# A change to a kernel

A Trainium2 kernel in raw Bass for eight cores. Each change is traced through the code before it is run; then its result is given, and at the end why.

## The inputs

From the reference program:

~~~python
D_MODEL = 1024
BATCH = 8
SEQ = 4096
DEPTH = 1
DEC_BATCH = 128
DEC_SEQ = 1
PAST_LEN = 16384
N_META = 16
MIX_WIDTH = D_MODEL
ATTN_WIDTH = MIX_WIDTH // 2
POOL_WIDTH = MIX_WIDTH - ATTN_WIDTH
HEAD_DIM = 64
N_HEADS = ATTN_WIDTH // HEAD_DIM
N_KV_HEADS = max(1, N_HEADS // 4)
GQA_GROUP = N_HEADS // N_KV_HEADS
WINDOW = 128
BLOCK = 128
SM_SCALE = HEAD_DIM ** -0.5
POOL_WINDOWS = (2, 4, 8, 16)
N_POOL_GROUPS = len(POOL_WINDOWS)
POOL_GROUP_WIDTH = POOL_WIDTH // N_POOL_GROUPS
POOL_STATE = max(POOL_WINDOWS) - 1
D_FF = ((8 * D_MODEL // 3 + 127) // 128) * 128
CONV_WIDTH = 3
CONV_STATE = CONV_WIDTH - 1
QKV_WIDTH = (N_HEADS + 2 * N_KV_HEADS) * HEAD_DIM
IN_WIDTH = QKV_WIDTH + POOL_WIDTH
RMS_EPS = 1e-6
F32 = jnp.float32
def setup_inputs(seed: int = 0) -> dict:
    key = jax.random.key(seed)
    ks = jax.random.split(key, 24)
    def nrm(k, shape, scale):
        return jax.random.normal(k, shape, F32) * scale
    def gain(k, shape):
        return 1.0 + nrm(k, shape, 0.05)
    return {
        'x_prompt': nrm(ks[0], (BATCH, SEQ, D_MODEL), 1.0),
        'x_sample': nrm(ks[1], (DEC_BATCH, DEC_SEQ, D_MODEL), 1.0),
        'cache_k': nrm(ks[2], (DEPTH, DEC_BATCH, WINDOW, N_KV_HEADS, HEAD_DIM), 1.0),
        'cache_v': nrm(ks[3], (DEPTH, DEC_BATCH, WINDOW, N_KV_HEADS, HEAD_DIM), 1.0),
        'state_pool': nrm(ks[4], (DEPTH, DEC_BATCH, POOL_STATE, POOL_WIDTH), 1.0),
        'state_conv': nrm(ks[5], (DEPTH, DEC_BATCH, CONV_STATE, 2 * D_FF), 1.0),
        'meta': nrm(ks[6], (N_META, D_MODEL), 1.0),
        'w_in': nrm(ks[7], (DEPTH, D_MODEL, IN_WIDTH), D_MODEL ** -0.5),
        'b_in': nrm(ks[8], (DEPTH, IN_WIDTH), 0.02),
        'sinks': nrm(ks[9], (DEPTH, N_HEADS), 1.0),
        'w_pool': nrm(ks[10], (DEPTH, N_POOL_GROUPS, POOL_GROUP_WIDTH, POOL_GROUP_WIDTH), POOL_GROUP_WIDTH ** -0.5),
        'pool_scale': 1.0 + nrm(ks[11], (DEPTH, POOL_WIDTH), 0.1),
        'g_attn_out': gain(ks[12], (DEPTH, ATTN_WIDTH)),
        'g_pool_out': gain(ks[13], (DEPTH, POOL_WIDTH)),
        'w_o': nrm(ks[14], (DEPTH, MIX_WIDTH, D_MODEL), MIX_WIDTH ** -0.5),
        'g_pre_mix': gain(ks[15], (DEPTH, D_MODEL)),
        'g_post_mix': gain(ks[16], (DEPTH, D_MODEL)),
        'g_pre_ffn': gain(ks[17], (DEPTH, D_MODEL)),
        'g_post_ffn': gain(ks[18], (DEPTH, D_MODEL)),
        'w_up': nrm(ks[19], (DEPTH, D_MODEL, 2 * D_FF), D_MODEL ** -0.5),
        'conv_w': nrm(ks[20], (DEPTH, CONV_WIDTH, 2 * D_FF), CONV_WIDTH ** -0.5),
        'conv_b': nrm(ks[21], (DEPTH, 2 * D_FF), 0.02),
        'w_down': nrm(ks[22], (DEPTH, D_FF, D_MODEL), D_FF ** -0.5),
    }
~~~

## The kernel

This version passes the check below. Parts that the changes do not touch are left out, as marked.

~~~python
import contextlib
import numpy as np
import concourse.bass as bass
import concourse.mybir as mybir
from concourse.bass_utils import run_bass_kernel_spmd
F32 = mybir.dt.float32
BF16 = mybir.dt.bfloat16
AF = mybir.ActivationFunctionType
ALU = mybir.AluOpType
AX = mybir.AxisListType
D = 1024
NIN = 1280
DFF = 2816
# ... lines 14 to 25 left out
class Banks:
    def __init__(self):
        self.freed_by = {}
    def claim(self, bank, sem, value):
        before = self.freed_by.get(bank)
        self.freed_by[bank] = (sem, value)
        return before
def build_program():
# ... lines 34 to 78 left out
    with contextlib.ExitStack() as top:
        t = Names()
        s = Names()
        def sb(stack, name, shape, dtype):
            return stack.enter_context(nc.sbuf_tensor(name, list(shape), dtype))
        def ring(stack, name, shape, dtype, n):
            return [sb(stack, "%s%d" % (name, i), shape, dtype) for i in range(n)]
        def sem(name):
            return top.enter_context(nc.semaphore(name))
        t.ps = top.enter_context(nc.psum_tensor("ps", [128, 8, 512], F32))
# ... lines 89 to 92 left out
        t.stat = ring(top, "stat", [128, 8], F32, 8)
        W_up01 = sb(top, "W_up01", [128, 24576], BF16)
        W_in = sb(top, "W_in", [128, 8 * NIN], BF16)
        t.W_up = [W_up01[:, 0:12288].rearrange("p (c h n) -> p c h n", c=8, h=2),
                  W_up01[:, 12288:24576].rearrange("p (c h n) -> p c h n", c=8, h=2),
                  W_in[:].rearrange("p (c h n) -> p c h n", c=8, h=2)]
        t.W_in = W_in[:].rearrange("p (c n) -> p c n", c=8)
        xT1 = sb(top, "xT1", [128, 8, 512], BF16)
        t.x1nT = xT1
        t.z = ring(top, "z", [128, D], F32, 2)
        t.ytmp = t.z
        b0 = sb(top, "block0", [128, 1024], F32)
        t.g_pre_ffn_bc = b0
        t.q0T = b0[:, 0:256].bitcast(BF16).rearrange("p (i n) -> p i n", i=4)
        t.dd0 = b0[:, 256:512].bitcast(BF16).rearrange("p (g n) -> p g n", g=4)
        t.U0 = b0[:, 512:640].rearrange("p (g n) -> p g n", g=4)
        t.A0 = b0[:, 640:768].rearrange("p (g n) -> p g n", g=4)
        t.sel = b0[:, 768:896].rearrange("p (r g b) -> p r g b", r=2, g=4)
        t.q0z = b0[:, 896:1024].rearrange("p (h b) -> p h b", h=8)
        early = W_up01[:].bitcast(F32)
        t.stage = [early[:, i * 1280:(i + 1) * 1280] for i in range(4)]
        t.Kc = early[:, 5120:7168].rearrange("p (b c) -> p b c", b=NS)
        t.Vc = early[:, 7168:9216].rearrange("p (b c) -> p b c", b=NS)
        t.KT = early[:, 9216:11264]
        t.spl = early[:, 11264:12288].rearrange("p (r c) -> p r c", r=2)
        s.bar = sem("bar")
        s.dve = sem("dve_step")
        s.pl = sem("pool_step")
        s.out = sem("d_out")
        s.out_p = sem("d_out_pool")
        s.a_xb = sem("a_xb")
        s.a_xT = sem("a_xT")
        s.a_tr = sem("a_tr")
# ... lines 126 to 131 stand in the diff
        s.probs = sem("probs")
        s.qk = sem("qk")
        s.pt0_sb = sem("pt0_sb")
        s.pt1_sb = sem("pt1_sb")
        s.pt_tr = sem("pt_tr")
        s.attn = sem("attn")
        s.pv = sem("pv")
        s.dd0 = sem("dd0")
        s.dd = sem("dd")
        s.wpool = sem("wpool")
        s.mix_p = sem("mix_p")
        s.pool_mm = sem("pool_mm")
        s.mix_a = sem("mix_a")
        s.mixT = sem("mixT")
        s.g_tr = sem("g_tr")
        s.wo_ready = sem("wo_ready")
        s.z = sem("z")
        s.wo_mm = sem("wo_mm")
        s.d_kc = sem("d_kc")
        s.kt_sb = sem("kt_sb")
        s.kt_tr = sem("kt_tr")
        s.q0z = sem("q0z")
        s.qk0 = sem("qk0")
        s.s_sb = sem("s_sb")
        s.s_mm = sem("s_mm")
        s.s_all = sem("s_all")
        s.d_spl = sem("d_spl")
        s.s_norm = sem("s_norm")
        s.s_pt = sem("s_pt")
        s.d_vc = sem("d_vc")
        s.s_ot = sem("s_ot")
        s.s_out = sem("s_out")
# ... lines 164 to 244 left out
        with contextlib.ExitStack() as s1:
# ... lines 246 to 253 left out
            t.b_v = sb(s1, "b_v", [128, 128], F32)
            t.b_k = sb(s1, "b_k", [128, 128], F32)
            t.g_post_mix_bc = sb(s1, "g_post_mix_bc", [128, D], F32)
            t.B = sb(s1, "B", [128, 8, 256], BF16)
            t.cinv = sb(s1, "cinv", [128, 4, 16], F32)
            t.ssq = ring(s1, "ssq", [128, 4], F32, 6)
            t.x = ring(s1, "x", [128, D], F32, 4)
            t.xb = ring(s1, "xb", [128, D], BF16, 2)
            t.xT = [sb(s1, "xT0", [128, 8, 512], BF16), xT1]
            t.qT = ring(s1, "qT", [128, 4, 512], BF16, 2)
            t.kT = ring(s1, "kT", [128, 640], BF16, 2)
            t.uT = sb(s1, "uT", [128, 4, HAL + 512], F32)
            t.win = ring(s1, "win", [128, HAL + 512], F32, 3)
            t.win_tmp = sb(s1, "win_tmp", [128, HAL + 512], F32)
            t.dd = ring(s1, "dd", [128, 4, 512], BF16, 2)
            t.v = ring(s1, "v", [128, 128], BF16, 12)
            t.kv_out = sb(s1, "kv_out", [128, 256], F32)
            t.mx = ring(s1, "mx", [128, 8], F32, 2)
            t.nm = ring(s1, "nm", [128, 8], F32, 2)
            t.den = ring(s1, "den", [128, 8], F32, 2)
            t.sd = ring(s1, "sd", [128, 8], F32, 2)
            t.es = ring(s1, "es", [128, 8], F32, 2)
            t.rd = ring(s1, "rd", [128, 8], F32, 2)
            t.P = ring(s1, "P", [128, 4, 256], BF16, 2)
            t.PT = ring(s1, "PT", [128, 8, 128], BF16, 2)
            t.attn = ring(s1, "attn_sb", [128, 512], F32, 2)
            t.mix_in = ring(s1, "mix_in", [128, D], BF16, 2)
# ... lines 281 to 312 left out
            st.ring = {}
# ... lines 314 to 323 left out
        with contextlib.ExitStack() as s2:
# ... lines 325 to 329 left out
            t.ssq2 = ring(s2, "ssq_f", [128, 4], F32, 8)
# ... lines 331 to 345 left out
            ffn_dve(nc.vector, t, s, st)
            ffn_pool(nc.gpsimd, d, t, s, st)
            ffn_sp(nc.sync, d, t, s, st)
            nc.sync.wait_ge(s.out, 16 * st.out)
            nc.gpsimd.wait_ge(s.out_p, 16 * st.out_p)
    return nc
def stage_end(nc, s, st, n):
    nc.sync.wait_ge(s.out, 16 * st.out)
    nc.sync.wait_ge(s.out_p, 16 * st.out_p)
    nc.tensor.drain().then_inc(s.bar, 1)
    nc.scalar.drain().then_inc(s.bar, 1)
    nc.vector.drain().then_inc(s.bar, 1)
    nc.sync.drain().then_inc(s.bar, 1)
    nc.scalar.wait_ge(s.bar, 4 * n)
    nc.vector.wait_ge(s.bar, 4 * n)
    nc.gpsimd.wait_ge(s.bar, 4 * n)
    nc.sync.wait_ge(s.bar, 4 * n)
def bank(t, i):
    return t.ps[:, i, :]
def bank_bf(t, i):
    return t.ps[:, i, :].bitcast(BF16).rearrange("p (c t) -> p c t", c=8)
def mean_sq(e, t, s, st, out, in_, n, done):
    e.tensor_scalar(out=out, in0=in_, scalar1=1.0 / n, scalar2=EPS, op0=ALU.mult, op1=ALU.add).then_inc(done, 1)
ORD = list(range(1, 13)) + [0] + list(range(13, 33))
POS = {B: p for p, B in enumerate(ORD)}
NSLOT = len(ORD)
FIRST_CHUNKS = ("k", "q0", "q1", "q2", "q3", "u3", "u2", "u1", "u0")
CHUNKS = ("k", "q0", "q1", "u3", "u2", "u1", "u0", "q2", "q3")
PARTS = ((("k",), ("q0",), ("q1",)), (("u3",), ("u2",), ("u1",)), (("u0",), ("v1",), ("q2",)), (("q3",), ("v2", "v3"), ("v4",)))
GROUP_ORDER = (3, 2, 1, 0)
TRB, PTB, PVB = 0, 5, 6
PTBS = (PTB, TRB)
# ... lines 378 to 388 stand in the diff
    B = ORD[p]
    if B == 0 or super_of(B) == 8:
        return None, None
    return super_of(B) + 1, (B - 1) % 4
def norm_of_slot(p):
    B = ORD[p]
    return B + 8 if 0 < B <= 28 else None
def norm_after_slot(p):
    for n in range(p + 1, NSLOT):
        if norm_of_slot(n) is not None:
            return norm_of_slot(n) if norm_of_slot(p) is not None or p < 0 else None
    return None
def heads(half, j):
    return (4 * j + 2 * half, 4 * j + 2 * half + 1)
def ring_bank(st, key, sem, value):
    return take_bank(st, key, RING[len(st.ring) % 3], sem, value)
def take_bank(st, key, bk, sem, value):
    st.ring[key] = bk
    return bk, st.banks.claim(bk, sem, value)
def parts_of(p):
    sn, bi = next_super(p)
    return (sn, ((), (), ())) if sn is None else (sn, PARTS[bi])
def mix_pe(pe, t, s, st):
    claim = st.banks.claim
    def wait_bank(before):
        if before:
            pe.wait_ge(before[0], before[1])
    def a_tr(a):
        pe.wait_ge(s.a_xb, a + 1)
        wait_bank(claim(TRB, s.a_xT, a + 1))
        for c in range(8):
            ins = pe.transpose(out=bank_bf(t, TRB)[:, c, :], in_=t.xb[a % 2][:, c * 128:(c + 1) * 128], identity=t.ident_b[:])
        ins.then_inc(s.a_tr, 1)
    def project(sn, name, bk=None):
        c0 = {"k": 512}.get(name) if name == "k" else 128 * int(name[1]) + (768 if name[0] == "u" else 0)
        n = chunk_no(sn, name)
        pe.wait_ge(s.a_xT, 4 * sn + 1)
        bk, before = ring_bank(st, (sn, name), s.g_ev, n + 1) if bk is None else take_bank(st, (sn, name), bk, s.g_ev, n + 1)
        wait_bank(before)
        for c in range(8):
            ins = pe.matmul(out=bank(t, bk), lhsT=t.W_in[:, c, c0:c0 + 128], rhs=t.xT[sn % 2][:, c, :], start=(c == 0), stop=(c == 7))
        ins.then_inc(s.g_mm, 1)
    def values(B, bk=None):
        sn, bi = super_of(B), (B - 1) % 4
        pe.wait_ge(s.a_xT, B + 1)
        if bi == 2 and B > 4:
# ... lines 435 to 441 stand in the diff
        for c in range(8):
            ins = pe.matmul(out=bank(t, bk)[:, v0:v0 + c1 - c0], lhsT=t.xT[sn % 2][:, c, bi * 128:(bi + 1) * 128], rhs=t.W_in[:, c, c0:c1],
                            start=(c == 0), stop=(c == 7))
        ins.then_inc(s.v_mm, 1)
    def qk(p, half):
        B = ORD[p]
        if B > 0:
            sn, bi = super_of(B), (B - 1) % 4
            pe.wait_ge(s.g_ev, chunk_no(sn, ("q1", "q3")[half]) + 1)
            pe.wait_ge(s.k_halo, sn)
        if p == 0:
            pe.wait_ge(s.d_bias, 16)
        k0 = 240 if B == 0 else 0
        for g in range(2):
            wait_bank(claim(QKB[g], s.probs, 8 * p + 4 * half + 2 * g + 2))
            h = heads(half, g)[0]
            pe.matmul(out=bank(t, QKB[g]).rearrange("p (i k) -> p i k", i=2)[:, :, k0:256], lhsT=t.ident_b[:],
                      rhs=t.B[:, h:h + 2, k0:256], start=True, stop=False)
        for i in range(2):
            for g in range(2):
                gs = slice(64 * g, 64 * g + 64)
                ch = 2 * half + i
                if B == 0:
                    ins = pe.matmul(out=bank(t, QKB[g])[:, i * 256 + 240:i * 256 + 256], lhsT=t.q0T[gs, ch, :], rhs=t.k0m[gs, :],
                                    start=False, stop=(i == 1))
                else:
                    ins = pe.matmul(out=bank(t, QKB[g])[:, i * 256:(i + 1) * 256], lhsT=t.qT[sn % 2][gs, ch, bi * 128:(bi + 1) * 128],
                                    rhs=t.kT[sn % 2][gs, bi * 128:bi * 128 + 256], start=False, stop=(i == 1))
        ins.then_inc(s.qk, 1)
    def pt(p, half):
        pe.wait_ge(s.probs, 8 * p + 4 * half + 4)
        wait_bank(claim(PTBS[half], s.pt0_sb if half == 0 else s.pt1_sb, p + 1))
# ... lines 474 to 477 left out
    def pv(p):
        B = ORD[p]
        if B > 0:
            pe.wait_ge(s.v_sb, B)
        pe.wait_ge(s.pt0_sb, p + 1)
        pe.wait_ge(s.pt1_sb, p + 1)
        wait_bank(claim(PVB, s.attn, p + 1))
        for half in range(2):
            for n in range(4):
                h = heads(half, n // 2)[n % 2]
                for kb in (1,) if B == 0 else (0, 1):
                    v = t.v0 if B == 0 or B + kb == 1 else t.v[(B - 1 + kb) % 12]
                    ins = pe.matmul(out=bank(t, PVB)[:, h * 64:(h + 1) * 64], lhsT=t.PT[half][:, 2 * n + kb, :],
                                    rhs=v[:, (h // 4) * 64:(h // 4 + 1) * 64], start=(kb == 0 or B == 0), stop=(kb == 1))
        ins.then_inc(s.pv, 1)
    def pool_mm(p):
        B = ORD[p]
        if B == 0:
            pe.wait_ge(s.dd0, 5)
            dd = t.dd0
        else:
            pe.wait_ge(s.dd, 4 * super_of(B))
            dd = t.dd[super_of(B) % 2][:, :, ((B - 1) % 4) * 128:((B - 1) % 4 + 1) * 128]
        if p == 0:
            pe.wait_ge(s.wpool, 1)
        wait_bank(claim(PVB, s.mix_p, p + 1))
        for g in range(4):
            ins = pe.matmul(out=bank(t, PVB)[:, g * 128:(g + 1) * 128], lhsT=dd[:, g, :], rhs=t.W_pool[:, g, :], start=True, stop=True)
        ins.then_inc(s.pool_mm, 1)
    def e_tr(p):
        pe.wait_ge(s.mix_a, p + 1)
        pe.wait_ge(s.mix_p, p + 1)
        wait_bank(claim(PVB, s.mixT, p + 1))
        for c in range(8):
            ins = pe.transpose(out=bank_bf(t, PVB)[:, c, :], in_=t.mix_in[p % 2][:, c * 128:(c + 1) * 128], identity=t.ident_b[:])
        ins.then_inc(s.g_tr, 1)
    def wo(p, half):
        if half == 0:
# ... lines 516 to 522 stand in the diff
                            start=(c == 0), stop=(c == 7))
        ins.then_inc(s.wo_mm, 1)
    def sample(p):
        k = p - 1
        if 0 <= k < 4:
            pe.wait_ge(s.d_kc, 16)
            wait_bank(claim(TRB, s.kt_sb, k + 1))
            for i in range(4):
                ins = pe.transpose(out=bank(t, TRB)[:, i * 128:(i + 1) * 128], in_=t.Kc[:, 4 * k + i, :], identity=t.ident_f[:])
            ins.then_inc(s.kt_tr, 1)
        elif k == 4:
            pe.wait_ge(s.kt_sb, 4)
            pe.wait_ge(s.q0z, 8)
            pe.wait_ge(s.qk0, 1)
            wait_bank(claim(TRB, s.s_sb, 2))
            for b in range(NS):
                pe.matmul(out=bank(t, TRB)[:, 0:128].rearrange("p (h b) -> p h b", b=NS)[:, :, b], lhsT=t.KT[:, b * 128:(b + 1) * 128],
                          rhs=t.q0z[:, :, b], start=True, stop=True)
            pe.matmul(out=bank(t, TRB)[:, 128:129], lhsT=t.qk0[:], rhs=t.ones[:], start=True, stop=True).then_inc(s.s_mm, 1)
        elif k == 5:
            pe.wait_ge(s.s_sb, 2)
            wait_bank(claim(TRB, s.s_all, 1))
            pe.transpose(out=bank(t, TRB)[:, 0:128], in_=t.St[:], identity=t.ident_f[:]).then_inc(s.s_mm, 1)
        elif k == 6:
            pe.wait_ge(s.d_spl, 48)
            wait_bank(claim(TRB, s.dd0, 5))
            for g in range(4):
                for r in range(2):
                    ins = pe.matmul(out=bank(t, TRB)[:, g * NS:(g + 1) * NS], lhsT=t.spl[0:120, r, g * 128:(g + 1) * 128],
                                    rhs=t.sel[0:120, r, g, :], start=(r == 0), stop=(r == 1))
            ins.then_inc(s.s_mm, 1)
        elif k == 7:
# ... lines 555 to 581 left out
    claim(PTB, s.cw_sb, 1)
    for i in range(4):
        ins = pe.transpose(out=bank(t, PTB)[:, i * 44:(i + 1) * 44], in_=t.cw_in[0:44, i, :], identity=t.ident_f[0:44, 0:44])
# ... lines 585 to 598 left out
    for i, c0 in enumerate((512, 0, 128, 256)):
        for c in range(8):
            ins = pe.matmul(out=bank(t, 4)[:, i * 128:(i + 1) * 128], lhsT=t.W_in[:, c, c0:c0 + 128], rhs=x0[:, c, :],
# ... lines 602 to 608 left out
    claim(PTB, s.z0, 1)
    for c in range(8):
        ins = pe.matmul(out=bank(t, PTB)[:, 0:256], lhsT=x0[:, c, :], rhs=t.W_in[:, c, 512:768], start=(c == 0), stop=(c == 7))
# ... lines 612 to 629 left out
    for B in range(1, 5):
# ... lines 631 to 633 left out
    for p in range(NSLOT):
        sn, parts = parts_of(p)
        def part(i):
            for x in parts[i]:
                if x[0] == "v":
                    values(4 * (sn - 1) + int(x[1]), PARTB[i])
                else:
                    project(sn, x, PARTB[i])
        pt(p, 0)
        part(0)
        pt(p, 1)
        if p > 0:
            wo(p - 1, 0)
        pv(p)
        sample(p)
        if p + 1 < NSLOT:
            qk(p + 1, 1)
        pool_mm(p)
        if p > 0:
            wo(p - 1, 1)
        part(1)
        if norm_of_slot(p) is not None:
            a_tr(norm_of_slot(p))
        part(2)
        if p + 2 < NSLOT:
            qk(p + 2, 0)
        e_tr(p)
    wo(NSLOT - 1, 0)
    wo(NSLOT - 1, 1)
def mix_act(act, d, t, s, st):
# ... lines 664 to 668 left out
    def evacuate(sn, name):
        n = chunk_no(sn, name)
        ps = bank(t, st.ring[(sn, name)])
# ... lines 672 to 681 left out
        act.activation(out=out, in_=ps, func=AF.Identity, bias=bias, scale=scale).then_inc(s.g_ev, 1)
    def exps(p, half, js):
        B = ORD[p]
# ... lines 685 to 712 left out
    def f_sq_pool(p):
        act.wait_ge(s.pool_mm, p + 1)
        act.activation(out=t.mix_in[p % 2][:, 512:1024], in_=bank(t, PVB), func=AF.Square,
                       accum_out=t.ssq[2 + p % 2][:, 1:2]).then_inc(s.f_sq, 1)
    def mix_in_pool(p):
        act.wait_ge(s.f_rstd, p + 1)
        act.activation(out=t.mix_in[p % 2][:, 512:1024], in_=bank(t, PVB), func=AF.Copy,
                       scale=t.stat[2 + p % 2][:, 3:4]).then_inc(s.mix_p, 1)
    def g_sq(p, half):
# ... lines 722 to 727 left out
        act.activation(out=t.z[p % 2][:, half * 512:(half + 1) * 512], in_=bank(t, st.ring[("wo", p, half)]), func=AF.Square,
# ... lines 729 to 752 left out
    for g in range(4):
        ps = bank(t, 3)[:, g * 128:(g + 1) * 128]
        act.activation(out=t.U0[:, g, 16:32], in_=ps[:, 112:128], func=AF.Identity, bias=t.fm[:, 6 + g:7 + g], scale=1.0).then_inc(s.u0, 1)
        act.activation(out=t.us0[:, g, :], in_=ps[:, 0:16], func=AF.Identity, bias=t.fm[:, 6 + g:7 + g], scale=1.0).then_inc(s.u0, 1)
    act.wait_ge(s.z_mm, 2)
    act.wait_ge(s.q0_zero, 1)
    ps = bank(t, 4)[:, 0:128]
    act.activation(out=t.kT[1][:, 0:128], in_=ps, func=AF.Identity, bias=t.fm[:, 4:5], scale=1.0).then_inc(s.k_halo, 1)
    act.activation(out=t.k0m[:], in_=ps[:, 112:128], func=AF.Identity, bias=t.fm[:, 4:5], scale=1.0)
    act.activation(out=t.k0f[:], in_=ps[:, 0:16], func=AF.Identity, bias=t.fm[:, 4:5], scale=1.0).then_inc(s.k0f, 1)
    for i in range(4):
        ps = bank(t, 6)[:, 0:128] if i == 3 else bank(t, 4)[:, 128 * (i + 1):128 * (i + 2)]
        if i == 3:
            act.wait_ge(s.z_mm, 3)
        act.activation(out=t.q0T[:, i, :], in_=ps, func=AF.Identity, bias=t.fmq[:, i:i + 1], scale=0.125)
        for g in range(2):
            gs = slice(64 * g, 64 * g + 64)
            act.activation(out=t.q0z[gs, 4 * g + i, :], in_=ps[gs, 0:16], func=AF.Identity, bias=t.fm[gs, i:i + 1],
# ... lines 771 to 786 left out
    for p in range(NSLOT):
        sn, parts = parts_of(p)
        def part(i):
            for x in parts[i]:
                if x[0] != "v":
                    evacuate(sn, x)
        if p + 1 < NSLOT:
            exps(p + 1, 0, (0,))
        pt_evac(p)
        if p + 1 < NSLOT:
            exps(p + 1, 0, (1,))
        part(0)
        if p > 0:
            g_sq(p - 1, 0)
        if norm_after_slot(p) is not None:
# ... lines 802 to 805 left out
        if p + 1 < NSLOT:
# ... lines 807 to 809 left out
        part(1)
        mix_in_pool(p)
        part(2)
        if p + 1 < NSLOT:
            sink_exp(p + 1)
    g_sq(NSLOT - 1, 0)
    g_sq(NSLOT - 1, 1)
def mix_dve(dve, t, s, st):
    def step(ins):
        st.dve += 1
        ins.then_inc(s.dve, 1)
        dve.wait_ge(s.dve, st.dve)
    def a_mean(a):
        dve.wait_ge(s.a_sq, a + 1)
        mean_sq(dve, t, s, st, t.stat[a % 2][:, 0:1], t.ssq[a % 2][:, 0:1], D, s.a_ms)
    def a_scale(a):
        dve.wait_ge(s.a_rstd, a + 1)
        if a > 32:
            dve.wait_ge(s.d_gpre, 16)
            dve.scalar_tensor_tensor(out=t.xb[a % 2][:], in0=t.x[a % 4][:], scalar=t.stat[a % 2][:, 1:2], in1=t.g_pre_ffn_bc[:],
                                     op0=ALU.mult, op1=ALU.mult).then_inc(s.a_xb, 1)
            return
        dve.tensor_scalar(out=t.xb[a % 2][:], in0=t.x[a % 4][:], scalar1=t.stat[a % 2][:, 1:2], scalar2=None,
                          op0=ALU.mult).then_inc(s.a_xb, 1)
    def a_evac(a):
        dve.wait_ge(s.a_tr, a + 1)
        if a == 0:
            out = t.x0T[:]
        else:
            sn, bi = super_of(a), (a - 1) % 4
            if sn > 2:
                dve.wait_ge(s.v_mm, 4 * (sn - 2))
            out = t.xT[sn % 2][:, :, bi * 128:(bi + 1) * 128]
        dve.tensor_copy(out=out, in_=bank_bf(t, TRB)).then_inc(s.a_xT, 1)
    def v_evac(B):
        dve.wait_ge(s.v_mm, B + 1 if B > 4 and (B - 1) % 4 == 1 else B)
# ... lines 846 to 857 stand in the diff
        h = heads(half, j)[0]
        dve.wait_ge(s.qk, 2 * p + half + 1)
        if p >= 2 and half == 0 and j == 0:
            dve.wait_ge(s.sd, p - 1)
            dve.wait_ge(s.probs, 8 * (p - 1))
        step(dve.tensor_reduce(out=t.mx[p % 2][:, h:h + 2], in_=bank(t, QKB[j]).rearrange("p (i k) -> p i k", i=2)[:, :, k0:256],
                               axis=AX.X, op=ALU.max))
        dve.tensor_scalar(out=t.nm[p % 2][:, h:h + 1], in0=t.mx[p % 2][:, h:h + 1], scalar1=-1.0, scalar2=t.nsink[:, h:h + 1],
                          op0=ALU.mult, op1=ALU.min)
        dve.tensor_scalar(out=t.nm[p % 2][:, h + 1:h + 2], in0=t.mx[p % 2][:, h + 1:h + 2], scalar1=-1.0, scalar2=t.nsink[:, h + 1:h + 2],
                          op0=ALU.mult, op1=ALU.min).then_inc(s.scores, 1)
    def recip(p):
        dve.wait_ge(s.den, p + 1)
        dve.reciprocal(out=t.rd[p % 2][:], in_=t.den[p % 2][:]).then_inc(s.rd, 1)
    def pt_evac(p):
        dve.wait_ge(s.pt_tr, 2 * p + 1)
        if p > 0:
            dve.wait_ge(s.pv, p)
        dve.tensor_copy(out=t.PT[0][:], in_=bank_bf(t, PTB)).then_inc(s.pt0_sb, 1)
    def attn(p):
        dve.wait_ge(s.pv, p + 1)
        dve.wait_ge(s.rd, p + 1)
        if p >= 2:
            dve.wait_ge(s.mix_a, p - 1)
        dve.tensor_tensor(out=t.attn[p % 2][:].rearrange("p (h e) -> p h e", h=8),
                          in0=bank(t, PVB).rearrange("p (h e) -> p h e", h=8),
                          in1=t.rd[p % 2][:].unsqueeze(2).to_broadcast([128, 8, 64]), op=ALU.mult).then_inc(s.attn, 1)
        if ORD[p] == 0:
            dve.wait_ge(s.d_attns, 128)
            dve.wait_ge(s.attn, p + 1)
            dve.tensor_copy(out=t.attn[p % 2][0:NS, :], in_=t.attn0[0:NS, :]).then_inc(s.attn_s, 1)
    def diff(sn, idx):
        w = 4 * (sn - 1) + idx
        g = GROUP_ORDER[idx]
        dve.wait_ge(s.win_sum, w + 1)
        if idx == 0 and sn > 2:
            dve.wait_ge(s.pool_mm, POS[4 * (sn - 2)] + 1)
        dve.scalar_tensor_tensor(out=t.dd[sn % 2][:, g, :], in0=t.win[w % 3][:, HAL:HAL + 512], scalar=1.0 / POOL_W[g],
                                 in1=t.uT[:, g, HAL:HAL + 512], op0=ALU.mult, op1=ALU.subtract).then_inc(s.dd, 1)
# ... lines 897 to 903 left out
    def mixT(p):
# ... lines 905 to 907 left out
        dve.tensor_copy(out=t.mixT[:], in_=bank_bf(t, PVB)).then_inc(s.mixT, 1)
    def g_mean(p):
        q = t.ssq[4 + p % 2]
        dve.wait_ge(s.g_sq, 2 * p + 2)
        step(dve.tensor_tensor(out=q[:, 2:3], in0=q[:, 0:1], in1=q[:, 1:2], op=ALU.add))
        mean_sq(dve, t, s, st, t.stat[4 + p % 2][:, 0:1], q[:, 2:3], D, s.g_ms)
    def z_out(p):
        dve.wait_ge(s.g_rstd, p + 1)
        if p == 0:
            dve.wait_ge(s.d_gpm, 16)
        for half in range(2):
            dve.scalar_tensor_tensor(out=t.z[p % 2][:, half * 512:(half + 1) * 512], in0=bank(t, st.ring[("wo", p, half)]),
                                     scalar=t.stat[4 + p % 2][:, 1:2], in1=t.g_post_mix_bc[:, half * 512:(half + 1) * 512],
                                     op0=ALU.mult, op1=ALU.mult).then_inc(s.z, 1)
    def sample(p):
        k = p - 1
        if k == 0:
            dve.wait_ge(s.dd0_zero, 1)
            for g in range(4):
                dve.wait_ge(s.sum0, (1, 2, 3, 4)[g])
                src = (t.A0, t.B0, t.C0, t.E0)[g]
                step(dve.tensor_tensor(out=t.d0[:], in0=src[:, 16:32] if g == 3 else src[:, 0, 16:32], in1=t.cinv[:, g, :], op=ALU.mult))
# ... lines 930 to 941 left out
        elif k == 5:
# ... lines 943 to 945 left out
            dve.scalar_tensor_tensor(out=t.Sall[:, 0:128], in0=bank(t, TRB)[:, 0:128], scalar=0.125, in1=t.sbias[:, 0:128], op0=ALU.mult,
                                     op1=ALU.add).then_inc(s.s_all, 1)
            step(dve.scalar_tensor_tensor(out=t.Sall[:, 128:129], in0=t.sm[:, 7:8], scalar=0.125, in1=t.sbias[:, 128:129], op0=ALU.mult,
                                          op1=ALU.add))
            step(dve.tensor_reduce(out=t.sm[:, 0:1], in_=t.Sall[:], axis=AX.X, op=ALU.max))
            step(dve.tensor_tensor(out=t.sm[:, 1:2], in0=t.sm[:, 0:1], in1=t.sink_hb[:], op=ALU.max))
            dve.tensor_scalar(out=t.sm[:, 2:3], in0=t.sm[:, 1:2], scalar1=-1.0, scalar2=None, op0=ALU.mult).then_inc(s.s_max, 1)
        elif k == 6:
            dve.wait_ge(s.s_mm, 3)
            step(dve.tensor_tensor(out=t.ws0[:].rearrange("p g b -> p (g b)"), in0=bank(t, TRB)[:, 0:64],
                                   in1=t.us0[:].rearrange("p g b -> p (g b)"), op=ALU.add))
# ... lines 957 to 962 left out
            step(dve.tensor_tensor(out=t.sm[:, 5:6], in0=t.sm[:, 3:4], in1=t.sm[:, 4:5], op=ALU.add))
            step(dve.reciprocal(out=t.sm[:, 6:7], in_=t.sm[:, 5:6]))
            dve.tensor_scalar(out=t.Pm[:], in0=t.Pm[:], scalar1=t.sm[:, 6:7], scalar2=None, op0=ALU.mult).then_inc(s.s_norm, 1)
        elif k == 9:
# ... lines 967 to 969 left out
            for g in range(2):
                gs = slice(64 * g, 64 * g + 64)
                dve.scalar_tensor_tensor(out=t.o_hb[gs, :], in0=t.vn_hb[gs, :], scalar=t.Pm[gs, 128:129], in1=bank(t, TRB)[gs, 64 * g:64 * g + 64],
                                         op0=ALU.mult, op1=ALU.add).then_inc(s.s_out, 1)
# ... lines 974 to 1017 left out
    dve.tensor_copy(out=t.cwb[:].rearrange("p c i -> p i c"), in_=bank(t, PTB)[:, 0:176].rearrange("p (i c) -> p i c", i=4)).then_inc(s.cw_sb, 1)
    step(dve.tensor_reduce(out=t.meta_rows[:], in_=t.ident_f[:, 112:128], axis=AX.X, op=ALU.add))
# ... lines 1020 to 1027 left out
    dve.tensor_tensor(out=t.z0[:, 0:256], in0=bank(t, PTB)[:, 0:256], in1=t.b_kvu[:, 0:256], op=ALU.add).then_inc(s.z0, 1)
    a_scale(4)
    dve.wait_ge(s.z_mm, 5)
    dve.tensor_tensor(out=t.z0[:, 256:768], in0=bank(t, 7), in1=t.b_kvu[:, 256:768], op=ALU.add).then_inc(s.z0, 1)
# ... lines 1032 to 1034 left out
    step(dve.tensor_copy(out=t.b_k[:], in_=t.b_kvu[:, 0:128]))
    dve.wait_ge(s.d_const, 80)
    dve.tensor_scalar(out=t.nsink[:], in0=t.sink_bc[:], scalar1=-1.0, scalar2=None, op0=ALU.mult).then_inc(s.fm, 1)
    dve.tensor_tensor(out=t.W_pool[:].rearrange("p g e -> p (g e)"), in0=t.wp_in[:], in1=t.ps_bc[:], op=ALU.mult).then_inc(s.wpool, 1)
    dve.wait_ge(s.wpool, 1)
    dve.wait_ge(s.fm, 3)
    for a in range(5, 9):
        a_mean(a)
        scale_wo(2 * a - 10)
        a_scale(a)
        scale_wo(2 * a - 9)
        if a == 8:
            for B in range(1, 5):
                v_evac(B)
        a_evac(a)
        if a < 7:
            for j in range(2):
                score(0, a - 5, j)
    a_mean(9)
    diff(1, 0)
    for p in range(NSLOT):
        sn, parts = parts_of(p)
        B = ORD[p]
        bi = (B - 1) % 4 if B > 0 else None
        def part(i):
            for x in parts[i]:
                if x[0] == "v":
                    v_evac(4 * (sn - 1) + int(x[1]))
        if p + 1 < NSLOT:
            score(p + 1, 0, 0)
        pt_evac(p)
        if p > 0:
# ... lines 1067 to 1072 stand in the diff
        if p == 0:
# ... lines 1074 to 1082 stand in the diff
        f_mean(p)
        if sn is not None and bi == 2:
            diff(sn, 0)
        if sn is not None and bi == 3:
            diff(sn, 1)
        mix_in_attn(p)
        part(1)
        if p > 0:
# ... lines 1091 to 1105 stand in the diff
    return 16 * sum(2 if ORD[x] == 0 else 1 for x in range(p % 2, p + 1, 2))
def mix_pool(pool, d, t, s, st):
    def step(ins):
        st.pl += 1
        ins.then_inc(s.pl, 1)
        pool.wait_ge(s.pl, st.pl)
    def power(out, in_, n, done):
        m = t.mhalf[:] if n == 1 else t.mhalf[:].to_broadcast([128, n])
        pool.tensor_tensor(out=out, in0=in_, in1=m, op=ALU.pow).then_inc(done, 1)
    def a_pow(a):
        pool.wait_ge(s.a_ms, a + 1)
        power(t.stat[a % 2][:, 1:2], t.stat[a % 2][:, 0:1], 1, s.a_rstd)
    def f_pow(p):
        pool.wait_ge(s.f_ms, p + 1)
        power(t.stat[2 + p % 2][:, 2:4], t.stat[2 + p % 2][:, 0:2], 2, s.f_rstd)
    def g_pow(p):
        pool.wait_ge(s.g_ms, p + 1)
        power(t.stat[4 + p % 2][:, 1:2], t.stat[4 + p % 2][:, 0:1], 1, s.g_rstd)
    def sink_diff(p):
        pool.wait_ge(s.scores, 4 * p + 4)
        if p >= 2:
            pool.wait_ge(s.es, p - 1)
        pool.tensor_tensor(out=t.sd[p % 2][:], in0=t.nm[p % 2][:], in1=t.nsink[:], op=ALU.subtract).then_inc(s.sd, 1)
    def den_sum(p):
        pool.wait_ge(s.probs, 8 * p + 8)
        pool.wait_ge(s.es, p + 1)
        pool.tensor_tensor(out=t.den[p % 2][:], in0=t.den[p % 2][:], in1=t.es[p % 2][:], op=ALU.add).then_inc(s.den, 1)
    def store(p):
        B = ORD[p]
        z = t.z[p % 2]
        pool.wait_ge(s.z, 2 * p + 2)
        if B == 0:
            pool.wait_ge(s.d_fillb, 32)
            pool.dma_start(out=d.x1[0:NS, :], in_=z[0:NS, :], accum_op=ALU.add).then_inc(s.d_z[p % 2], 16)
            pool.dma_start(out=d.x1[112:128, :], in_=z[112:128, :], accum_op=ALU.add).then_inc(s.d_z[p % 2], 16)
        else:
            sn = super_of(B)
            pool.wait_ge(s.d_fill[sn % 2], 16 * ((sn + 1) // 2))
            pool.dma_start(out=d.y_prompt[(B - 1) * 128:B * 128, :], in_=z[:], accum_op=ALU.add).then_inc(s.d_z[p % 2], 16)
    def sums(sn, idx):
# ... lines 1146 to 1153 left out
        for k in range(g + 1):
            dst = R if (g - k) % 2 == 0 else X
            lo, sh = (1, 3, 7, 15)[k], 1 << k
            ins = pool.tensor_tensor(out=dst[:, lo:528], in0=src[:, lo:528], in1=src[:, lo - sh:528 - sh], op=ALU.add)
# ... lines 1158 to 1160 left out
            else:
                step(ins)
# ... lines 1163 to 1170 left out
    def block0_sums():
        pool.tensor_tensor(out=t.A0[:, :, 1:32], in0=t.U0[:, :, 1:32], in1=t.U0[:, :, 0:31], op=ALU.add).then_inc(s.sum0, 1)
        pool.wait_ge(s.sum0, 1)
        pool.tensor_tensor(out=t.B0[:, :, 3:32], in0=t.A0[:, 1:4, 3:32], in1=t.A0[:, 1:4, 1:30], op=ALU.add).then_inc(s.sum0, 1)
        pool.wait_ge(s.sum0, 2)
        pool.tensor_tensor(out=t.C0[:, :, 7:32], in0=t.B0[:, 1:3, 7:32], in1=t.B0[:, 1:3, 3:28], op=ALU.add).then_inc(s.sum0, 1)
        pool.wait_ge(s.sum0, 3)
        pool.tensor_tensor(out=t.E0[:, 15:32], in0=t.C0[:, 1, 15:32], in1=t.C0[:, 1, 7:24], op=ALU.add).then_inc(s.sum0, 1)
    def load_up_part(q, r):
        j0, j1 = WUP_GROUPS[q]
        hv, c = r // 4, 2 * (r % 4)
        c0, c1 = hv * DFF + j0 * 128, hv * DFF + j1 * 128
        pool.dma_start(out=t.W_up[q][:, c:c + 2, hv, :],
                       in_=d.w_up[c * 128:(c + 2) * 128, c0:c1].rearrange("(c p) n -> p c n", p=128)).then_inc(s.d_wup[q], 16)
# ... lines 1185 to 1210 left out
    for p in range(NSLOT):
        sn, bi = next_super(p)
        B = ORD[p]
# ... lines 1214 to 1217 left out
        f_pow(p)
        if p + 1 < NSLOT:
            sink_diff(p + 1)
        if p > 0:
            g_pow(p - 1)
        if norm_after_slot(p) is not None:
            a_pow(norm_after_slot(p))
        if p > 0:
            store(p - 1)
        if p + 1 < NSLOT:
            den_sum(p + 1)
        if p == 0:
            pool.dma_start(out=t.Vc[:], in_=d.cv.rearrange("b k c -> k b c")).then_inc(s.d_vc, 16)
        if sn is not None:
            if bi == 0:
                halos(sn)
            elif bi == 1:
                sums(sn, 0)
            elif bi == 2:
                sums(sn, 1)
                sums(sn, 2)
            else:
                sums(sn, 3)
        if 13 <= p < 29:
            if p == 13:
                pool.wait_ge(s.attn_s, 1)
            load_up_part((p - 13) // 8, (p - 13) % 8)
        elif p >= 29:
            if p == 29:
                pool.wait_ge(s.v_mm, 32)
            load_up_part(2, 2 * (p - 29))
            load_up_part(2, 2 * (p - 29) + 1)
# ... lines 1250 to 1256 stand in the diff
    last = NSLOT - 1
    g_pow(last)
    store(last)
def mix_sp(sp, d, t, s, st):
    def load_x(a):
        if a >= 4:
            sp.wait_ge(s.a_xb, a - 3)
        sp.dma_start(out=t.x[a % 4][:], in_=d.xp[(a - 1) * 128:a * 128, :]).then_inc(s.d_x[a % 4], 16)
    def load_win(c):
        if c >= 4:
            sp.wait_ge(s.win, 2 * (c - 3))
        sp.dma_start(out=t.stage[c % 4][:], in_=d.w_in[c * 128:(c + 1) * 128, :]).then_inc(s.d_win[c % 4], 16)
    def load_wo(c):
        sp.wait_ge(s.win, 2 * (c + 5)) if c < 4 else sp.wait_ge(s.wo_ready, c - 3)
        sp.dma_start(out=t.stage[c % 4][:, 0:1024], in_=d.w_o[c * 128:(c + 1) * 128, :]).then_inc(s.d_wo[c % 4], 16)
    def prefill(sn):
        if sn > 2:
            sp.wait_ge(s.d_fill[sn % 2], 16 * ((sn - 1) // 2))
        sp.dma_start(out=d.y_prompt[(sn - 1) * 512:sn * 512, :], in_=d.xp[(sn - 1) * 512:sn * 512, :]).then_inc(s.d_fill[sn % 2], 16)
    load_win(0)
    load_win(1)
    sp.dma_start(out=t.ident_f[:], in_=d.c_ident).then_inc(s.d_ident, 16)
    sp.dma_start(out=t.rows[0:4, 0:64], in_=d.b_in[:, 0:256].rearrange("o (i e) -> (o i) e", i=4)).then_inc(s.d_rows, 16)
    sp.dma_start(out=t.rows[0:4, 64:128], in_=d.b_in[:, 256:512].rearrange("o (i e) -> (o i) e", i=4)).then_inc(s.d_rows, 16)
    sp.dma_start(out=t.rows[4:10, :], in_=d.b_in[:, 512:1280].rearrange("o (i e) -> (o i) e", i=6)).then_inc(s.d_rows, 16)
    sp.dma_start(out=t.rows[10:18, :], in_=d.g_pre_mix.rearrange("o (i e) -> (o i) e", i=8)).then_inc(s.d_rows, 16)
    sp.dma_start(out=t.rows[18:22, :], in_=d.g_attn.rearrange("o (i e) -> (o i) e", i=4)).then_inc(s.d_rows, 16)
    sp.dma_start(out=t.rows[22:26, :], in_=d.g_pool.rearrange("o (i e) -> (o i) e", i=4)).then_inc(s.d_rows, 16)
    sp.wait_ge(s.x_zero, 1)
    sp.dma_start(out=t.x[0][0:NS, :], in_=d.xs).then_inc(s.d_x[0], 16)
    sp.dma_start(out=t.x[0][112:128, :], in_=d.meta).then_inc(s.d_x[0], 16)
    load_win(2)
# ... lines 1289 to 1298 left out
    sp.dma_start(out=t.b_v[:], in_=d.b_in[:, 640:768].partition_broadcast(128)).then_inc(s.d_const, 16)
# ... lines 1300 to 1355 left out
MINI = NWIN * 4
# ... lines 1357 to 1360 left out
GV = ((0, 1), (2, 3))
# ... lines 1362 to 1372 left out
def ffn_pe(pe, t, s, st):
    claim = st.banks.claim
    def norm_tr(n):
        M = norm_rows(n)
        pe.wait_ge(s.n_xb, n - 3)
        before = claim(TR2[n % 2], s.n_xT, n - 3)
        pe.wait_ge(before[0], before[1])
# ... lines 1380 to 1383 left out
    def up(w, j):
# ... lines 1385 to 1388 left out
        for hv in range(2):
            bk = GV[k % 2][hv]
            before = claim(bk, s.conv, 4 * k + 3 + hv)
            pe.wait_ge(before[0], before[1])
            for c in range(8):
                ins = pe.matmul(out=bank(t, bk), lhsT=up_weights(t, hv, j, c), rhs=t.x1nT[:, c, :],
                                start=(c == 0), stop=(c == 7))
            ins.then_inc(s.up_mm, 1)
    def down(w, i, j0=0, j1=NJ):
        n = 4 * w + i
        M = tail_rows(n)
        for half in range(2):
            bk = tail_banks(n)[half]
            if j0 == 0:
                before = claim(bk, s.t_y, 2 * n + half + 1)
                pe.wait_ge(before[0], before[1])
            for j in range(j0, j1):
# ... lines 1406 to 1409 left out
                ins = pe.matmul(out=bank(t, bk)[0:M, :], lhsT=t.a_sb[:, j, i * 128:i * 128 + M],
# ... lines 1411 to 1413 left out
    def mini_up():
        for m in range(2):
            k = NWIN * NJ + m
            for hv in range(2):
                bk = GV[k % 2][hv]
                before = claim(bk, s.m_conv, 2 * m + hv + 1)
                pe.wait_ge(before[0], before[1])
                for jj in range(11):
                    for c in range(8):
                        ins = pe.matmul(out=bank(t, bk)[:, jj * MCOLS:(jj + 1) * MCOLS], lhsT=up_weights(t, hv, 11 * m + jj, c),
                                        rhs=t.x1nT_m[:, c, :], start=(c == 0), stop=(c == 7))
                ins.then_inc(s.up_mm, 1)
    def mini_down():
        pe.wait_ge(s.a_mul, NWIN * NJ + 2)
        for half in range(2):
            bk = tail_banks(MINI)[half]
            before = claim(bk, s.t_y, 2 * MINI + half + 1)
            pe.wait_ge(before[0], before[1])
            for j in range(NJ):
                ins = pe.matmul(out=bank(t, bk)[0:32, :], lhsT=t.a_m[:, j, :], rhs=t.W_dn[:, j, half * 512:(half + 1) * 512],
# ... lines 1434 to 1464 left out
def ffn_act(act, t, s):
# ... lines 1466 to 1485 left out
    def tail_sq(n, half):
# ... lines 1487 to 1489 left out
        elif half == 0:
            act.wait_ge(s.d_z[n % 2], z_dmas(NSLOT - 1 - (NSLOT - 1 - n) % 2))
# ... lines 1492 to 1524 left out
        for half in range(2):
# ... lines 1526 to 1528 left out
def ffn_dve(dve, t, s, st):
# ... lines 1530 to 1546 left out
    def conv(w, j):
        k = w * NJ + j
        for i in (1, 0):
            for hv in range(2):
# ... lines 1551 to 1555 left out
                dve.scalar_tensor_tensor(out=c, in0=bank(t, GV[k % 2][hv])[:, i:i + WOUT], scalar=t.cwb[:, hv * NJ + j, i:i + 1],
                                         in1=c, op0=ALU.mult, op1=ALU.add).then_inc(s.conv, 1)
    def tail_mean(n):
# ... lines 1559 to 1562 left out
        dve.tensor_tensor(out=q[0:M, 2:3], in0=q[0:M, 0:1], in1=q[0:M, 1:2], op=ALU.add).then_inc(s.dve, 1)
# ... lines 1564 to 1575 left out
    def mini_conv(m, hv):
        ch = hv * NJ + 11 * m
        P = mini_bank(t, m, hv)
        S = t.sc_sb2[:, ch:ch + 11, :].rearrange("p j (b i) -> p j i b", i=2)
# ... lines 1580 to 1583 left out
        def step(ins):
            st.dve += 1
            ins.then_inc(s.dve, 1)
            dve.wait_ge(s.dve, st.dve)
        dve.wait_ge(s.m_up, 2 * m + hv + 1)
        dve.wait_ge(s.a_mul, NWIN * NJ - 1 + m)
        step(dve.tensor_tensor(out=C, in0=P[:, :, 2:MCOLS], in1=weight(2, 32), op=ALU.mult))
        for i in (1, 0):
            step(dve.tensor_tensor(out=X[:, :, 0:16], in0=P[:, :, i:i + 16], in1=weight(i, 16), op=ALU.mult))
            step(dve.tensor_tensor(out=X[:, :, 16:32], in0=S[:, :, i, :], in1=weight(i, 16), op=ALU.mult))
            step(dve.tensor_tensor(out=C, in0=C, in1=X, op=ALU.add))
        dve.tensor_tensor(out=C, in0=C, in1=weight(3, 32), op=ALU.add).then_inc(s.m_conv, 1)
# ... lines 1596 to 1632 left out
def ffn_pool(pool, d, t, s, st):
# ... lines 1634 to 1643 left out
    def store(n):
# ... lines 1645 to 1647 left out
        if n == MINI:
            pool.wait_ge(s.d_ys, 16)
            pool.dma_start(out=d.y_prompt[SEQ - 16:SEQ, :], in_=y[0:16, :], accum_op=ALU.add).then_inc(s.d_y[n % 2], 16)
            pool.dma_start(out=d.y_sample, in_=y[16:32, :], accum_op=ALU.add).then_inc(s.d_y[n % 2], 16)
        else:
# ... lines 1653 to 1655 left out
            pool.dma_start(out=d.y_prompt[r:r + M, :], in_=y[0:M, :], accum_op=ALU.add).then_inc(s.d_y[n % 2], 16)
# ... lines 1657 to 1665 left out
    for hv in range(2):
        c0, c1 = hv * DFF + j0 * 128, hv * DFF + j1 * 128
        pool.dma_start(out=t.W_up[3][:, :, hv, :], in_=d.w_up[:, c0:c1].rearrange("(c p) n -> p c n", p=128)).then_inc(s.d_wup[3], 16)
# ... lines 1669 to 1699 left out
def ffn_sp(sp, d, t, s, st):
# ... lines 1701 to 1711 left out
    sp.wait_ge(s.d_z[0], z_dmas(NSLOT - 1))
    sp.wait_ge(s.d_z[1], z_dmas(NSLOT - 2))
# ... lines 1714 to 1816 left out
~~~

## The check

Each version is built for the chip and then run in the instruction-level simulator with its race detector on. The run must end, and the outputs must be finite and agree with the reference within bounds. A version can fail by a data race, a semaphore race, a deadlock, NaN or inf, wrong values, a read of memory that it has not written, or a refusal by the build. The simulator fills memory that was never written with NaN and refuses most reads of bytes that still belong to an earlier tile.

## Change 1, to the kernel above

~~~diff
--- before.py
+++ after.py
@@ -126,6 +126,7 @@
         s.g_ev = sem("g_ev")
         s.g_mm = sem("g_mm")
         s.v_sb = sem("v_sb")
+        s.kv_rows = sem("kv_rows")
         s.v_mm = sem("v_mm")
         s.k_halo = sem("k_halo")
         s.d_bias = sem("d_bias")
@@ -378,11 +379,17 @@
 QKB = (3, 4)
 RING = (1, 2, 7)
 WOB = (1, 2)
-PARTB = (2, PTB, 7)
+PARTB = (7, PTB, 7)
 def super_of(B):
     return (B - 1) // 4 + 1
 def chunk_no(s, name):
     return 9 * (s - 1) + (FIRST_CHUNKS if s == 1 else CHUNKS).index(name)
+def wo_bank(p, half):
+    if p < 28:
+        return WOB[half]
+    return (PTB, PVB)[half] if p == NSLOT - 1 else (7, 1, 2)[(2 * (p - 28) + half) % 3]
+def late(p):
+    return p >= 29
 def v_column(B):
     return 128 if B > 4 and (B - 1) % 4 == 2 else 0
 def next_super(p):
@@ -435,7 +442,7 @@
             st.ring[("v", B)] = bk
             claim(bk, s.v_sb, B)
         else:
-            bk, before = ring_bank(st, ("v", B), s.v_sb, B) if bk is None else take_bank(st, ("v", B), bk, s.v_sb, B)
+            bk, before = ring_bank(st, ("v", B), s.v_sb, B) if bk is None else take_bank(st, ("v", B), bk, *((s.kv_rows, 2) if B == 32 else (s.v_sb, B)))
             wait_bank(before)
         c0, c1 = (512, 768) if B == 32 else (640, 768)
         v0 = v_column(B)
@@ -516,7 +523,7 @@
             pe.wait_ge(s.mixT, p + 1)
         if p == 0 and half == 0:
             pe.wait_ge(s.wo_ready, 8)
-        bk, before = take_bank(st, ("wo", p, half), (WOB if p < NSLOT - 1 else (PTB, PVB))[half], s.z, 2 * p + half + 1)
+        bk, before = take_bank(st, ("wo", p, half), wo_bank(p, half), s.z, 2 * p + half + 1)
         wait_bank(before)
         for c in range(8):
             ins = pe.matmul(out=bank(t, bk), lhsT=t.mixT[:, c, :], rhs=t.W_o[:, c, half * 512:(half + 1) * 512],
@@ -846,12 +853,12 @@
         ps = bank(t, st.ring[("v", B)])[:, v_column(B):]
         if B > 12:
             dve.wait_ge(s.pv, POS[B - 11] + 1)
-        if B == 32:
-            step(dve.tensor_tensor(out=t.kv_out[:, 128:256], in0=ps[:, 128:256], in1=t.b_v[:], op=ALU.add))
-            step(dve.tensor_tensor(out=t.kv_out[:, 0:128], in0=ps[:, 0:128], in1=t.b_k[:], op=ALU.add))
-            dve.tensor_copy(out=t.v[B % 12][:], in_=t.kv_out[:, 128:256]).then_inc(s.v_sb, 1)
-        else:
-            dve.tensor_tensor(out=t.v[B % 12][:], in0=ps[:, 0:128], in1=t.b_v[:], op=ALU.add).then_inc(s.v_sb, 1)
+        c0 = 128 if B == 32 else 0
+        dve.tensor_tensor(out=t.v[B % 12][:], in0=ps[:, c0:c0 + 128], in1=t.b_v[:], op=ALU.add).then_inc(s.v_sb, 1)
+    def kv_rows():
+        ps = bank(t, st.ring[("v", 32)])
+        dve.tensor_tensor(out=t.kv_out[:, 128:256], in0=ps[:, 128:256], in1=t.b_v[:], op=ALU.add).then_inc(s.kv_rows, 1)
+        dve.tensor_tensor(out=t.kv_out[:, 0:128], in0=ps[:, 0:128], in1=t.b_k[:], op=ALU.add).then_inc(s.kv_rows, 1)
     def score(p, half, j):
         B = ORD[p]
         k0 = 240 if B == 0 else 112 if B == 1 else 0
@@ -1067,6 +1074,8 @@
             mixT(p - 1)
         if p + 1 < NSLOT:
             score(p + 1, 0, 1)
+        if p > 1 and late(p - 1):
+            z_out(p - 2)
         if norm_of_slot(p) is not None:
             a_scale(norm_of_slot(p))
         recip(p)
@@ -1074,9 +1083,13 @@
             diff(1, 1)
             diff(1, 2)
         if bi == 0:
+            if p > 0:
+                diff(super_of(B), 2)
             diff(super_of(B), 3)
         attn(p)
         sample(p)
+        if p == 28:
+            kv_rows()
         if p + 1 < NSLOT:
             score(p + 1, 1, 0)
             score(p + 1, 1, 1)
@@ -1091,15 +1104,14 @@
             g_mean(p - 1)
         if norm_of_slot(p) is not None:
             a_evac(norm_of_slot(p))
+        part(2)
+        if p > 0 and not late(p):
+            z_out(p - 1)
         if norm_after_slot(p) is not None:
             a_mean(norm_after_slot(p))
-        if p > 0:
-            z_out(p - 1)
-        if sn is not None and bi == 3:
-            diff(sn, 2)
-        part(2)
     last = NSLOT - 1
     mixT(last)
+    z_out(last - 1)
     g_mean(last)
     z_out(last)
 def z_dmas(p):
@@ -1250,7 +1262,7 @@
         if p == POS[30]:
             pool.wait_ge(s.pp_sb, 1)
             pool.dma_start(out=d.pool_prompt, in_=t.pp_sb[0:15, :]).then_inc(s.out_p, 16)
-            pool.wait_ge(s.v_sb, 32)
+            pool.wait_ge(s.kv_rows, 2)
             pool.dma_start(out=d.k_prompt, in_=t.kv_out[:, 0:128]).then_inc(s.out_p, 16)
             pool.dma_start(out=d.v_prompt, in_=t.kv_out[:, 128:256]).then_inc(s.out_p, 16)
             st.out_p += 3
~~~

### Trace

1. The hunks, in order.
 - A new semaphore `kv_rows`.
 - `PARTB` becomes `(7, PTB, 7)`. New `wo_bank` uses banks 7, 1, 2 in rotation for p = 28 to 31. New `late(p)` is p >= 29.
 - `values`: for block 32 the bank is released by `kv_rows` 2 instead of `v_sb` 32.
 - `wo` takes its bank from `wo_bank`.
 - `v_evac` writes only `t.v`. A new function `kv_rows()` writes both halves of `kv_out` and increments `kv_rows` twice.
 - DVE loop: `z_out(p - 2)` early in late slots, `diff(super_of(B), 2)` in slots with bi 0, `kv_rows()` at p == 28, `part(2)` moved up, `z_out(p - 1)` only when not late, and a tail `z_out(last - 1)`.
 - The Pool wait before the k/v stores becomes `kv_rows` 2.

2. `PARTB[0]` = 7. In one slot, part(0) and part(2) now share bank 7. Part(0) holds k, u3, u0 or q3, each released by `g_ev`. Part(2) claims 7 and waits for that `g_ev`; the next slot's part(0) waits for part(2)'s release, `g_ev` or `v_sb`. ACT evacuates part(0) before part(2) in its own loop, so the claims chain without a cycle.

3. `wo_bank`. p=27 uses 1, 2; p=28 uses 7, 1; p=29 uses 2, 7; p=30 uses 1, 2; p=31 uses 7, 1; p=32 uses PTB, PVB. `wo(28, 0)` is issued in slot 29, where `ORD[29]` = 29 is in super 8, so there are no parts. Its previous claim on 7 is block 32's, so it waits for `kv_rows` 2. `wo(29, 1)` in slot 30 waits for z >= 57, from `z_out(28)`.

4. Is every `z_out` issued once, and can the delay deadlock? Slots 1 to 28 issue `z_out(0)` to `z_out(27)`. Slots 30, 31 and 32 issue 28, 29 and 30; the tail issues 31 and 32. `z_out(28)` in slot 30 needs `g_mean(28)` from slot 29, earlier on DVE. Pool in slot 30 runs `g_pow(29)` before `store(29)`, and `store(29)` waits for z >= 60 from DVE slot 31. DVE's `recip(31)`, which needs `den_sum(31)` queued behind that store, comes after `z_out(29)` in the same slot. No cycle shows in these lines.

5. `diff(sn, 2)` moves from the bi 3 slot to the next bi 0 slot. For B=5 it is `diff(2, 2)`, then `diff(2, 3)`; for B=13 (slot 13) `diff(4, 2)`; for B=29 `diff(8, 2)`. Slot 0 is excluded because `diff(1, 2)` runs there. The order 0, 1, 2, 3 holds, so the `dd` counts still reach 4 per super before `pool_mm`. The `win` ring has three slots: sum w reuses the slot of diff w-3, and sum (sn, 3) needs diff (sn, 0), which is done two slots earlier. The reuse wait itself lies in lines left out.

6. Which slot produces block 32's rows? `ORD` puts block 28 at p=28 (12 entries, then block 0, then 13 onwards). `next_super(28)`: super 7, so sn = 8, bi = 3, and PARTS[3] = q3, (v2, v3), v4. v4 is block 4*7+4 = 32. So `values(32, 7)` is issued on PE in part(2) of slot 28, after `pool_mm(28)`, `wo(27, 1)`, part(1) and `a_tr(36)`.

7. When does DVE run `kv_rows()`? In the same slot, at `if p == 28: kv_rows()`, directly after `attn(28)` and `sample(28)`, and before `score(29, 1, ...)`, part(1) and part(2). So it stands ahead of `v_evac(32)`, which holds DVE's only wait for block 32's matmul (`dve.wait_ge(s.v_mm, ...)`). The old code read `kv_out`'s source inside `v_evac` behind that wait. The new function body has no wait: it reads `bank(t, st.ring[("v", 32)])`, bank 7, and increments.

8. Could some earlier wait cover it? The highest `v_mm` wait on DVE before it is for block 29 (v1, slot 27), a value of 29. `attn(28)` waited for `pv` 29, and PE issues `pv(28)` well before `values(32)`. So nothing makes the matmul precede the read. The `v_evac(32)` wait comes later in the queue.

9. Could the reverse order hold, the read ordered before the write? PE's `values(32)` claims bank 7 and waits for the release by q3, a `g_ev` from ACT. Other PE waits between: probs and `dd` for work that precedes `kv_rows()` on DVE, `a_xb` 37 from `a_scale(36)`, also earlier, and `v_mm`-side banks whose releases precede it. `score(29, 1, ...)` follows `kv_rows()`, but what depends on it is `pt(29, 1)`, in slot 29. None of the printed PE waits before `values(32)` needs an increment made after `kv_rows()`.

10. So the DVE reads of bank 7 and PE's eight matmuls into it are unordered. Bank 7 at that time holds q3, and ACT's `evacuate(8, "q3")` reads it in the same slot, with no semaphore between ACT and DVE. The Trainium skill's PSUM page states that two different engines on one bank and quadrant at once collide, reads against reads included, and that nothing arbitrates. On the likely schedule the read comes before the matmuls, so `kv_out` would also receive q3's values plus the biases, and k_prompt and v_prompt would be wrong.

11. The release is affected as well: `kv_rows` reaches 2 before block 32's matmul exists, so `wo(28, 0)` in slot 29 may overwrite bank 7 before `v_evac(32)` has read it. That is a second unordered pair on the same bank.

12. The remaining places: the Pool wait `kv_rows` 2 at p == 30 does cover both writes to `kv_out`. The new operands are PSUM plus one SBUF input on VectorE, which is legal. `part(2)` earlier in the DVE slot needs only its own waits.

13. Weighing: the bank rotation, the late `z_out` and the moved diff close. `kv_rows()` in slot 28 stands before the matmul that fills its bank, with no `v_mm` wait. That holds on every schedule, and the race detector should report it before outputs are compared; wrong k/v rows are the consequence. The forecast is a data race on PSUM bank 7.

Verdict before the run: it fails with a data race (chance of passing: 3 in 100).

### Result

The version failed with a data race.

~~~text
PsumBankConflict: PSUM bank conflict (core 0): DVE READ(ps) and the earlier Activation READ(ps) both use PSUM bank 7, partitions 0-31, and nothing orders them: the earlier instruction is Activation instruction #576 and engine DVE is only synchronized with Activation instructions through #573.
Prior Instruction I-6011 : ACT Activation out=[dt.bfloat16@qT0_set+1536:[[2048, 128], [1, 512]]] in=[dt.float32@ps_set+3584:[[4096, 128], [1, 512]], dt.float32@fmq_set+3:[[4, 128], [1, 1]], 0.125, 0] func=ActivationFunctionType.Identity  update:S[g_ev]++1
Current Instruction I-7952 : DVE TensorTensor out=[dt.float32@kv_out_set+128:[[256, 128], [1, 128]]] in=[dt.float32@ps_set+3712:[[4096, 128], [1, 128]], dt.float32@b_v_set:[[128, 128], [1, 128]]] op=AluOpType.add  update:S[kv_rows]++1
~~~

## Trying a fix

Steps 7 to 10 found this: `kv_rows()` (I-7952) reads bank 7 unordered with ACT's q3 evacuation (I-6011, Activation #576; DVE synchronized through #573). A repair must put both reads behind `v_evac(32)`'s `v_mm` wait; after `attn(29)` would deadlock, since `wo(28, 0)` needs them before `pv(29)`.

~~~diff
--- before.py
+++ after.py
@@ -1089,6 +1089,4 @@
         attn(p)
         sample(p)
-        if p == 28:
-            kv_rows()
         if p + 1 < NSLOT:
             score(p + 1, 1, 0)
@@ -1106,4 +1104,6 @@
             a_evac(norm_of_slot(p))
         part(2)
+        if p == 28:
+            kv_rows()
         if p > 0 and not late(p):
             z_out(p - 1)
~~~

After `part(2)` of slot 28, DVE has waited for `v_mm` 32. PE issued those matmuls only after q3's `g_ev`, so both DVE reads follow the ACT read and the matmuls. `kv_rows` 2 then also comes after `v_evac(32)`, which closes the overwrite by `wo(28, 0)`. PE needs nothing from `kv_rows` before slot 29, so no cycle appears. The remaining risk is a hidden fault in the late `z_out` or the moved `diff`, whose neighbouring waits are partly left out. Chance of passing: 88 in 100.

The patched version passed the check.

The run confirms that the move orders the reads and that no hidden fault follows; the patched version was not run on a chip. It cures the fault; the two adds now stand behind part(1) and part(2), ahead of `z_out(27)`. "A repair must" is too strong: by the printed lines `kv_rows()` could wait for `v_mm` 32 itself. "Closes the overwrite by `wo(28, 0)`" is false: `mixT` 29 already ordered it after `v_evac(32)`.

## Why change 1 failed

The deciding rule is in the message: two engines that use one PSUM bank and quadrant, reads against reads included, must be ordered; by the Trainium skill's PSUM page the two collide if they are there at the same time. Before the change `v_evac` read both halves behind its `v_mm` wait. By that page, if the two reads overlapped on a chip, the run would raise `PSUM_COLLISION` and the reads would mostly return wrong data; `kv_out` would likely also take q3's values (not run).

The trace in hindsight. The trace's forecast was right, and by the real cause: steps 7 and 8 hold, and step 10 names the pair that the message prints.

Step 11 is false: "may overwrite bank 7 before `v_evac(32)` has read it". `wo(28, 0)` waits for `mixT` 29, and DVE issues `mixT(28)` in slot 29, behind `v_evac(32)`.

Step 10's "no semaphore between ACT and DVE" is too wide: the message has DVE synchronized through #573, short of #576. Its "likely schedule" is a guess; the message shows no values.

Step 5's "two slots earlier" is one: `diff(sn, 0)` runs at bi 2, `sums(sn, 3)` at bi 3; its reuse wait was left out. Step 9 names only `pt(29, 1)` as depending on `score(29, 1, ...)`; `qk(30, 0)`, issued in slot 28, already waits for those `probs` through its bank claim, but it stands behind `values(32)` on PE, so the conclusion holds.

To carry over. When a PSUM read is split out of an evacuation and moved earlier in its engine's queue, check that it still follows a wait that covers the matmul that fills the bank. Then check that the bank's next claim does not wait on that read in front of work the reader needs.
